# A change to a kernel

A Trainium2 kernel in raw Bass. Each change is traced through the code before it is run; then its result is given, and at the end why.

## The inputs

From the reference program:

~~~python
D_MODEL = 2048
BATCH = 1
SEQ = 256
DEPTH = 1
MEM_LEN = 256
NORM_EPS = 1e-6
DA_HEADS = 8
DA_QK_DIM = 64
DA_V_DIM = 2 * DA_QK_DIM
DA_WIDTH = DA_HEADS * DA_V_DIM
Q_BLOCK = 128
HG_HEADS = 8
HG_DK = 128
HG_DV = 128
HG_WIDTH = HG_HEADS * HG_DV
HG_CHUNK = 64
MIX_WIDTH = DA_WIDTH + HG_WIDTH
DA_Q_COLS = DA_HEADS * 2 * DA_QK_DIM
DA_K_COLS = DA_HEADS * 2 * DA_QK_DIM
DA_V_COLS = DA_WIDTH
HG_KEY_COLS = HG_HEADS * HG_DK
HG_VAL_COLS = HG_HEADS * HG_DV
IN_SIZES = (DA_Q_COLS, DA_K_COLS, DA_V_COLS, HG_KEY_COLS, HG_KEY_COLS, HG_VAL_COLS, HG_VAL_COLS)
IN_COLS = sum(IN_SIZES)
IN_SPLITS = tuple(int(v) for v in np.cumsum(IN_SIZES)[:-1])
REL_BUCKETS = 32
REL_MAX_DIST = 128
CX_HEADS = 4
CX_HEAD_DIM = 128
CX_WIDTH = CX_HEADS * CX_HEAD_DIM
FFN_HIDDEN = ((8 * D_MODEL // 3 + 255) // 256) * 256
POOL_WINDOWS = (2, 4, 8, 16)
POOL_GROUPS = 4
POOL_WIDTH = D_MODEL // 2
POOL_GROUP_DIM = POOL_WIDTH // POOL_GROUPS
GLA_HEADS = 4
GLA_KEY_DIM = D_MODEL // 2
def setup_inputs(seed=0):
    out = dict(first_inputs(seed))
    for name, value in second_inputs(seed + 1).items():
        if name != "x":
            out[name + "_2"] = value
    return out
def setup_inputs(seed=0):
    import zlib
    import numpy as np
    out = dict(_drawn_inputs(seed))
    spreads = {}
    factors = {'mix_post_g': 2.951,
     'cross_pre_g': 3.73,
     'cross_post_g': 10.401,
     'ffn_pre_g': 3.147,
     'ffn_post_g': 44.586,
     'da_subln_g': 3.522,
     'hg_onorm_g': 5.03,
     'b_gate_2': 11.634,
     'pool_scale_2': 125.068,
     'gla_norm_2': 154.625,
     'b_branch_gates_2': 64.0,
     'norm_ffn_post_2': 25.089,
     'norm_mix_pre_2': 4.238,
     'w_gate_up_2': 3.65,
     'norm_mix_post_2': 21.239}
    for name, (base, spread) in spreads.items():
        noise = np.random.default_rng([zlib.crc32(name.encode()), seed]).standard_normal(out[name].shape)
        drawn = base * np.exp(spread * noise) if base else spread * noise
        out[name] = __import__('jax').numpy.asarray(drawn.astype(out[name].dtype))
    for name, factor in factors.items():
        out[name] = (out[name] * factor).astype(out[name].dtype)
    return out
~~~

## The kernel

This version passes the check below. Parts that the changes do not touch are left out, as marked.

~~~python
from contextlib import ExitStack
import numpy as np
import concourse.bass as bass
from concourse import mybir
F32 = mybir.dt.float32
F32R = mybir.dt.float32r
U8 = mybir.dt.uint8
ACT = mybir.ActivationFunctionType
ALU = mybir.AluOpType
AXX = mybir.AxisListType.X
P = 128
D = 2048
T = 256
# ... lines 14 to 18 left out
GOFF = {n: sum(GCOLS[:i]) for i, n in enumerate(GAINS)}
# ... lines 20 to 31 left out
    dead = np.broadcast_to(np.where(m > 255, -1e30, 0.0).astype(np.float32), (8, 384))
    masks = [i[:, None] == i[None, :]]
    for L in LEVELS:
# ... lines 35 to 50 left out
        need = {}
# ... lines 52 to 61 left out
    def op(self, e, fn, after=(), inc=True):
# ... lines 63 to 67 left out
    def dma(self, e, name, out, in_, after=()):
        if name not in self.sem:
            self.sem[name] = self.ctx.enter_context(self.nc.semaphore("d_" + name))
            self.n[name] = 0
        self.wait(e, after)
        self.n[name] += 16
        self.q[e].append(("dma", lambda g: g.dma_start(out, in_), name))
        return (name, self.n[name])
# ... lines 76 to 85 left out
def build(nc, A, out, scratch):
    ctx = ExitStack()
    with ctx:
        Q = Queues(nc, ctx)
        def sb(name, shape, dt=F32):
# ... lines 91 to 94 left out
        RH = sb("RH", [P, NH, 1024], F32R)
        RL = sb("RL", [P, NH, 1024], F32R)
        AH, AL = sb("AH", [P, 16, T], F32R), sb("AL", [P, 16, T], F32R)
        BH, BL = sb("BH", [P, 16, T], F32R), sb("BL", [P, 16, T], F32R)
        X = sb("X", [P, 2, D])
# ... lines 100 to 102 left out
        MASK = sb("MASK", [P, 8, P], U8)
# ... lines 104 to 106 left out
        RR = sb("RR", [P, 1, T])
        PS = ctx.enter_context(nc.psum_tensor("PS", [P, 8, 512], F32))
        ident, flip = EYE[:, 0:P], EYE[:, P:2 * P]
        def U(k, n=1):
            return AR[:, k * 2048:(k + n) * 2048]
        def gcol(name, c=0):
            return GC[:, GOFF[name] + c:GOFF[name] + c + 1]
# ... lines 114 to 118 left out
        def act(o, i, f=ACT.Copy, scale=1.0, bias=0.0, accum=None, after=()):
            return Q.op("act", lambda g: g.activation(o, i, f, bias=bias, scale=scale, accum_out=accum), after)
        def tt(o, a, b, f, after=(), e="dve"):
            return Q.op(e, lambda g: g.tensor_tensor(o, a, b, f), after)
        def ts(o, a, s1, s2, f0, f1=None, after=(), e="dve"):
# ... lines 124 to 126 left out
        def stt(o, a, s, b, f0, f1, after=()):
            return Q.op("dve", lambda g: g.scalar_tensor_tensor(o, a, s, b, f0, f1), after)
        def red(o, i, f, after=(), negate=False):
            return Q.op("dve", lambda g: g.tensor_reduce(o, i, AXX, f, negate=negate), after)
        def cp(o, i, after=(), e="dve"):
            return Q.op(e, lambda g: g.tensor_copy(o, i), after)
        def mm(o, l, r, start, stop, after=(), inc=False):
            return Q.op("pe", lambda g: g.matmul(o, l, r, start=start, stop=stop, skip_group_check=True), after, inc)
        def tr(o, i, after=(), inc=False):
            return Q.op("pe", lambda g: g.transpose(o, i, ident), after, inc)
        def split(src, h, l, scale=None, after=()):
            if scale is None:
                t = act(h, src, after=after)
                return tt(l, src, h.bitcast(F32), ALU.subtract, [t])
            t = act(h, src, scale=scale, after=after)
            return stt(l, src, scale, h.bitcast(F32), ALU.mult, ALU.subtract, [t])
        def splits(parts, after=()):
# ... lines 144 to 148 left out
        def rsqrt(ss, n, k, after):
            a, b = stat(k), stat(k)
            t = ts(a, ss, 1.0 / n, EPS, ALU.mult, ALU.add, after)
            return b, tt(b, a, NEG[:, 0:k], ALU.pow, [t], "pool")
        free = {b: [] for b in range(8)}
        slots, groups = [], {}
        def group(name, w, k0, nk, c0, nc_=512):
            per = min(nk, 1024 // nc_)
            ids = []
            for k in range(k0, k0 + nk, per):
                src = w[k * P:(k + per) * P, c0:c0 + nc_].rearrange("(k p) n -> p k n", p=P)
                ids.append(len(slots))
# ... lines 161 to 169 stand in the diff
        group("cq", A["w_cq"][0], 0, 16, 0)
        group("ckv1", A["w_ckv"][0], 0, 16, 512)
        for j in range(4):
            group(f"co{j}", A["w_co"][0], 0, 4, 512 * j)
        PARTS = [(0, 4), (4, 8), (8, 11)]
        def ffn_groups(tag, wg, wu, wo):
            for p, (a, b) in enumerate(PARTS):
                for j in range(a, b):
                    group(f"{tag}g{j}", wg, 0, 16, 512 * j)
                    group(f"{tag}u{j}", wu, 0, 16, 512 * j)
# ... lines 180 to 188 stand in the diff
            group(f"P{j}", w_in2, 0, 16, 512 * j)
        for j in range(4):
            group(f"G0{j}", w_in2, 0, 16, 7184 + 512 * j)
        for j in range(4):
            group(f"ya{j}", A["w_branch_a_2"][0], 0, 8, 512 * j)
        for j in range(4):
            group(f"V{j}", w_in2, 0, 16, 3072 + 512 * j)
        for j in range(4):
            group(f"R{j}", w_in2, 0, 16, 5136 + 512 * j)
        for j in range(4):
            group(f"G1{j}", w_in2, 0, 16, 9232 + 512 * j)
# ... lines 200 to 203 left out
        ffn_groups("H", A["w_ffn_gate_2"][0], A["w_ffn_up_2"][0], A["w_ffn_down_2"][0])
        raw_read, lo_done, pe_done = [], [], []
# ... lines 206 to 208 left out
        def ensure(n):
            while len(lo_done) <= min(n, len(slots) - 1):
                i = len(lo_done)
                src, per, w = slots[i]
# ... lines 213 to 221 left out
        sides = []
        def pump():
            for s in list(sides):
                if next(s, "end") == "end":
                    sides.remove(s)
        def side(s):
            sides.append(s)
        def drain(s=None):
            while (s in sides) if s is not None else sides:
                pump()
        def run(name, H, L, feature, banks, after=(), ready=None):
            ids = groups[name]
            last = None
            first = list(after) + [free[b] for b in banks]
            k = 0
            for si in ids:
                ensure(si + LA)
                _, per, w = slots[si]
                h = si % NH
                hi = RH[:, h, 0:per * w].rearrange("p (k n) -> p k n", k=per)
                lo = RL[:, h, 0:per * w].rearrange("p (k n) -> p k n", k=per)
                need = first + [lo_done[si]]
                first = []
                for j in range(per):
                    s0 = k == 0
                    if ready:
                        while ready[k] is None:
# ... lines 249 to 255 stand in the diff
                            mm(o, lo[:, j, cs], H[:, k, :], s0 and c % 2 == 0, False, need)
                            need = []
                            mm(o, hi[:, j, cs], H[:, k, :], False, False)
                            last = mm(o, hi[:, j, cs], L[:, k, :], False, fin, inc=j == per - 1 and c == 3)
                    else:
                        for b in range(2):
                            o = PS[:, banks[b], 0:w]
                            bs = slice(b * P, b * P + P)
                            mm(o, L[:, k, bs], hi[:, j, :], s0, False, need)
                            need = []
                            mm(o, H[:, k, bs], lo[:, j, :], False, False)
                            last = mm(o, H[:, k, bs], hi[:, j, :], False, fin, inc=j == per - 1 and b == 1)
                    k += 1
                    if j == per - 1:
                        pe_done.append(last)
                    if per == 2 or j == per - 1:
                        pump()
            return last
        turn = [0]
        def unit(n=2):
            b = 2 * (turn[0] % n)
            turn[0] += 1
            return [b, b + 1]
        def flat(banks):
            return PS[:, banks[0]:banks[1] + 1, :].rearrange("p b n -> p (b n)")
# ... lines 281 to 285 left out
        MEM = U(4, 2).rearrange("p (b d) -> p b d", b=2)
# ... lines 287 to 290 left out
        def norm_t(src, src_toks, H, L, gain, banks, dst_free=()):
            done = []
# ... lines 293 to 305 left out
        row_ready, row_read, col = [], [], [None]
# ... lines 307 to 337 left out
        def rowed(o, banks, after, k=None):
            src = flat(banks).rearrange("p (c t) -> p c t", t=T)
            o = o.rearrange("p (c t) -> p c t", t=T)
            r = RR[:, 0:1, :].broadcast_to([P, 4, T])
            if k is None:
                t = tt(o, src, r, ALU.mult, list(after) + row_ready)
            else:
                t = stt(o, src, k, r, ALU.mult, ALU.mult, list(after) + row_ready)
            free[banks[0]] = free[banks[1]] = [t]
            row_read.append(t)
            return t
        def coled(o, banks, after):
            for b in range(2):
                t = act(o[:, b, :], PS[:, banks[b], 0:o.shape[2]], scale=col[0][:, b:b + 1], after=list(after) + row_ready)
            free[banks[0]] = free[banks[1]] = [t]
            return t
        def gain_rows(name, after):
            return Q.dma("pool", "gb", U(8), A[name].broadcast_to([P, D]), after)
        GB = U(8).rearrange("p (a n) -> p a n", a=1)
        def post_norm(M, mtoks, ssq):
# ... lines 358 to 360 left out
            res = []
# ... lines 362 to 366 left out
        def token_groups(names, H, L, M, ready, d_gb, m_free, junk):
            ssq = stat(8).rearrange("p (b c) -> p b c", b=2)
            toks, last = [], [[], []]
            for c, n in enumerate(names):
                bk = unit()
                t = run(n, H, L, False, bk, (), ready if c == 0 else None)
                cs = slice(c * 512, c * 512 + 512)
                w = [t] + m_free()
                sq = lambda b, after: act(junk[b], PS[:, bk[b], :], ACT.Square, accum=ssq[:, b, c:c + 1],
                                           after=after + last[b])
                mul = lambda b, after: tt(M[:, b, cs], PS[:, bk[b], :], GB[:, 0, cs], ALU.mult, after)
                t0, v1 = sq(0, w), mul(1, w + [d_gb])
                t1, v0 = sq(1, [v1]), mul(0, [t0])
                last = [[t0], [t1]]
                free[bk[0]], free[bk[1]] = [v0], [t1]
                toks += [t1, v0]
            return ssq, toks
        al = list(range(8))
        xr = norm_t(X, d_x, AH, AL, GOFF["mix_pre_g"], al)
        rg = start_row(X, d_x, SP4, 7)
        mem_ready = []
        def mem_side():
# ... lines 389 to 402 stand in the diff
                for c in range(2):
                    for blk in range(2):
                        cc = 2 * i + c
                        t = tr(PS[:, b, c * T + blk * P:c * T + blk * P + P], MEM[:, blk, cc * P:cc * P + P],
                               sc + [d_eye] + free[b], inc=c == 1 and blk == 1)
                yield
                gm = GOFF["mem_norm_g"] + 2 * i
                t = splits([(PS[:, b, c * T:c * T + T], BH[:, 2 * i + c, :], BL[:, 2 * i + c, :],
                             GC[:, gm + c:gm + c + 1]) for c in range(2)], [t, d_gc])
                free[b] = [t]
                mem_ready.append(t)
        BIAS = U(8).rearrange("p (h n) -> p h n", h=8)
        bias_ready, lam_ready, lb_ready = [], [], []
        neglam, lb, oml = stat(1), stat(8), stat(8)
        def bias_side():
# ... lines 418 to 427 left out
            t2 = tt(x[0], lg, lg, ALU.subtract, [d_gc])
# ... lines 429 to 434 left out
            t2 = act(x[0], x[0], ACT.Exp, after=[t2])
# ... lines 436 to 449 left out
            for c in range(2):
                for b in (6, 7):
                    j = 2 * c + b - 6
                    t = mm(PS[:, b, :], flip, U(3)[:, 512 * j:512 * j + 512], True, True, [d, d_eye] + free[b], inc=True)
                    t = act(U(8)[:, 512 * j:512 * j + 512], PS[:, b, :], after=[t, d_mask])
                    free[b] = [t]
                    ts_.append(t)
                yield
            bias_ready.extend(ts_)
        LAM0 = 0.8 - 0.6 * float(np.exp(0.0))
        bias_g = [bias_side()]
# ... lines 461 to 496 stand in the diff
            qv, kv = hv(U(0)), hv(U(1))
# ... lines 498 to 504 stand in the diff
            t0 = tt(S[:, :, 0:256], PS[:, 4:6, 0:256], Bh.broadcast_to([P, 2, 256]), ALU.add,
                    done + bias_ready + s_free[h % 2])
            t1 = tt(S[:, :, 256:384], PS[:, 4:6, 256:384], Bh[:, :, P:T].broadcast_to([P, 2, P]), ALU.add, done)
            free[4] = free[5] = [t0, t1]
            nm, l, rc = stat(4), stat(4), stat(4)
            t0 = red(nm[:, 0:2], S[:, :, 0:256], ALU.max, [t0], negate=True)
            t1 = red(nm[:, 2:4], S[:, :, 256:384], ALU.max, [t1], negate=True)
            e = []
            for m in range(2):
                for c, cs, t in ((m, slice(0, 256), t0), (2 + m, slice(256, 384), t1)):
                    e.append(act(S[:, m, cs], S[:, m, cs], ACT.Exp, bias=nm[:, c:c + 1], accum=l[:, c:c + 1], after=[t]))
            yield
            yield
            t = Q.op("dve", lambda g: g.reciprocal(rc, l), e)
            t = ts(rc.rearrange("p (a m) -> p a m", m=2)[:, :, 1], rc.rearrange("p (a m) -> p a m", m=2)[:, :, 1],
                   neglam, None, ALU.mult, after=[t] + lam_ready)
            a = []
            for c, cs in ((0, slice(0, 256)), (2, slice(256, 384))):
                t1 = ts(S[:, 1, cs], S[:, 1, cs], rc[:, c + 1:c + 2], None, ALU.mult, after=[t])
# ... lines 524 to 529 stand in the diff
            yield
            t = act(aT, PS[:, 6, 0:384], after=[t] + a_free[h % 2])
# ... lines 532 to 538 stand in the diff
            yield
            t = cp(ODA[:, :, h, :], PS[:, 7, 0:T].rearrange("p (b d) -> p b d", b=2), [t] + bias_ready)
# ... lines 541 to 585 stand in the diff
            def products(lhs, rhs, need):
                pos = 0
                toks = {}
                for u in range(nu):
                    for s in range(2):
                        bk, o = banks[pos // 4], (pos % 4) * P
                        for c in range(kc):
                            t = mm(PS[:, bk, o:o + P], blk(lhs, u, c, s), blk(rhs, u, c, s), pos % 4 == 0 and c == 0,
                                   c == kc - 1, need + free[bk], inc=pos % 4 == 3 and c == kc - 1)
# ... lines 595 to 598 left out
            def pick(toks, mi):
                for n, bk in enumerate(banks):
                    d = dst[:, 512 * n:512 * n + 512].rearrange("p (r t) -> p r t", t=P)
                    m = MASK[:, mi:mi + 1, :].broadcast_to([P, 4, P])
                    src = PS[:, bk, :].rearrange("p (r t) -> p r t", t=P)
# ... lines 604 to 607 left out
            for L in todo:
# ... lines 609 to 617 left out
                bv, ev, qv, kv = w(b), w(E), w(q), w(k)
# ... lines 619 to 622 left out
                if L < 64:
                    t0 = tt(ev[:, :, L:2 * L], bv[:, :, L:2 * L], ref, ALU.subtract, aft)
                elif L == 64:
                    t0 = cp(ev[:, :, L:2 * L], bv[:, :, L:2 * L], aft)
                else:
                    t2 = cp(ev[:, :, P:T], bv[:, :, P:T], aft)
                    t0 = tt(ev[:, :, P + 64:T], ev[:, :, P + 64:T], bv[:, :, P + 63:P + 64].broadcast_to([P, n, 64]),
                            ALU.add, [t2])
                    t1 = tt(ev[:, :, 0:64], ev[:, :, 0:64], bv[:, :, 63:64].broadcast_to([P, n, 64]), ALU.add, [t1])
                t = act(E, E, ACT.Exp, scale=escale, after=[t0, t1])
                yield
# ... lines 634 to 639 stand in the diff
                    yield
                    pick(toks, 1 + LEVELS.index(L))
                    yield
                    continue
                bk = banks[0]
                for u in range(nu):
                    for c in range(kc):
                        t = mm(PS[:, bk, u * P:u * P + P], blk(E, u, c, 0), blk(E, u, c, 1), u == 0 and c == 0,
                               c == kc - 1, [t0, t1] + free[bk], inc=u == nu - 1 and c == kc - 1)
                e_busy = [t]
                yield
                t = cp(cross, PS[:, bk, 0:nu * P], [t] + list(cross_free))
                free[bk] = [t]
# ... lines 653 to 679 stand in the diff
        for j in range(2):
            bk = unit()
            t = run(f"i{j}", AH, AL, False, bk)
            for h in heads:
# ... lines 684 to 700 stand in the diff
                b = 4 + i % 2
                for c in range(2):
                    for blk in range(2):
                        t = tr(PS[:, b, c * T + blk * P:c * T + blk * P + P], o[:, blk, 2 * i + c, :],
                               da_normed + free[b], inc=c == 1 and blk == 1)
                yield
                hl = slice(2 * i, 2 * i + 2)
                t = split(PS[:, b, :].rearrange("p (c t) -> p c t", c=2), AH[:, hl, :], AL[:, hl, :], subg,
# ... lines 709 to 766 stand in the diff
        xr = norm_t(X, xt, AH, AL, GOFF["cross_pre_g"], al, [pe_done[groups["wo3"][-1]]])
        rg = start_row(X, xt, SP4, 7)
        QX, PX, PT = U(7)[:, 0:1024], U(0).rearrange("p (n k) -> p n k", k=T), U(1)
        bk = unit()
        t = run("cq", AH, AL, True, bk, (), xr)
        drain(rg)
        t = rowed(QX, bk, [t] + norm_done, float(P) ** -0.5)
        t_qx, pts = t, []
        def cross():
            yield
            sc, ex = [], []
# ... lines 778 to 808 left out
        bk = unit()
        u = run("ckv1", BH, BL, False, bk)
        tvx = act(VX, PS[:, bk[0]:bk[1] + 1, :], after=[u] + lev_done)
        free[bk[0]] = free[bk[1]] = [tvx]
        drain()
# ... lines 814 to 825 left out
        d_gb = gain_rows("cross_post_g", mt)
        ssq, mt = token_groups([f"co{c}" for c in range(4)], BH, BL, M23, oxr, d_gb, lambda: row_ready, SQ)
        xt = post_norm(M23, mt, ssq)
        AH, AL, BH, BL = BH, BL, AH, AL
        xr = norm_t(X, xt, BH, BL, GOFF["ffn_pre_g"], al, [pe_done[groups["cq"][-1]]])
        rg = start_row(X, xt, SP4, 7)
        def ffn(tag, inH, inL, hidH, hidL, in_ready, post, x_toks, hid_free, rg, old_mt):
# ... lines 833 to 839 left out
            for p, (a, b) in enumerate(PARTS):
                hid = []
                for j in range(a, b):
                    g = unit(4)
                    tg_ = run(f"{tag}g{j}", inH, inL, True, g, (), in_ready if j == 0 else None)
                    drain(rg)
# ... lines 846 to 852 left out
                    hl = slice(4 * (j - a), 4 * (j - a) + 4)
# ... lines 854 to 858 left out
                for c in range(4):
                    bk = unit(4)
                    t = run(f"{tag}o{p}_{c}", hidH, hidL, False, bk, (), hid if c == 0 else None)
                    cs = slice(512 * c, 512 * c + 512)
                    src = PS[:, bk[0]:bk[1] + 1, :]
# ... lines 864 to 869 left out
                    if p == 2:
                        for k in range(2):
                            t = act(SQ[k], Fa[:, k, cs], ACT.Square, accum=ssq[:, k, c:c + 1],
                                    after=[acc[c]] + row_ready + mt[-2:])
                        mt += [t, tt(Fa[:, :, cs], Fa[:, :, cs], GB[:, :, cs].broadcast_to([P, 2, 512]), ALU.mult,
                                     [t, d], "pool" if c < 3 else "dve")]
                hid_free = [pe_done[-1]]
            return post_norm(Fa, mt, ssq), mt
        xt, mt = ffn("F", BH, BL, AH, AL, xr, "ffn_post_g", sum(xt, []), [pe_done[groups["co3"][-1]]], rg, mt)
        xr = norm_t(X, xt, BH, BL, GOFF["norm_mix_pre_2"], al, [pe_done[groups["Fu10"][-1]]])
        rg = start_row(X, xt, SP4, 7)
        old = sum(xt, []) + mt
        WP = U(8).rearrange("p (g k n) -> p g k n", g=4, k=2)
        d_wp = Q.dma("pool", "wp", WP, A["w_pool_2"][0].rearrange("g (k p) n -> p g k n", p=P), mt)
# ... lines 884 to 914 stand in the diff
            yield
            for j in range(2):
                a, m = [], []
                for c in range(4 * j, 4 * j + 4):
                    z = PS[:, 4 + c // 2, (c % 2) * T:(c % 2) * T + T]
                    cs = slice(c * T, c * T + T)
                    m.append(ts(G2[:, cs], z, gcol("b_gate_2", c), 0.0, ALU.add, ALU.min, zt + old))
                for c in range(4 * j, 4 * j + 4):
# ... lines 923 to 931 stand in the diff
                for k in range(2):
                    ks = slice(1024 * j + 512 * k, 1024 * j + 512 * k + 512)
                    g_ready[j].append(Q.op("dve", lambda g, ks=ks: g.tensor_tensor_scan(
                        G2[:, ks], SM[:, :], G2[:, ks], 0.0, ALU.mult, ALU.add), [t]))
                yield
# ... lines 937 to 942 stand in the diff
            tq.append(rowed(U(0)[:, 1024 * j:1024 * j + 1024], bk, [t] + old, 0.0625))
        ATT2 = SP4
        AX2 = SM
        att_zero = []
        def gla_levels(j):
            while gs in sides:
# ... lines 949 to 955 stand in the diff
                              ATT2[:, 512 * j:512 * j + 512], AX2[:, 256 * j:256 * j + 256], 2, 2, [6 + j], 0.0625,
# ... lines 957 to 970 stand in the diff
            src, prev = pv, tp + old + gu_free
            bufs = [s0, s1, s0, s1]
# ... lines 973 to 983 stand in the diff
            end = []
            for g, w in enumerate((2, 4, 8, 16)):
                s, cs = bufs[g], slice(2 * g, 2 * g + 2)
                cnt = early[:, 16 * g:16 * g + 16].unsqueeze(1).broadcast_to([P, 2, 16])
                a = tt(tmp, s[:, cs, 0:16], cnt, ALU.mult, res[g] + prev + end)
                b = stt(s[:, cs, :], s[:, cs, :], 1.0 / w, pv[:, cs, :], ALU.mult, ALU.subtract, [a])
                b = tt(s[:, cs, 0:16], tmp, pv[:, cs, 0:16], ALU.subtract, [b])
# ... lines 991 to 1009 left out
        for j in range(4):
            bk = unit()
            t = run(f"G0{j}", BH, BL, True, bk)
            if j == 2:
                drain(ps_)
# ... lines 1015 to 1025 left out
        for s in lev:
            drain(s)
        V2 = U(0, 2).rearrange("p (b n) -> p b n", b=2)
        tv = []
# ... lines 1030 to 1111 left out
        drain()
# ... lines 1113 to 1123 left out
        d_gb = gain_rows("norm_mix_post_2", ox_ready)
# ... lines 1125 to 1127 left out
        xr = norm_t(X, xt, AH, AL, GOFF["norm_ffn_pre_2"], al, [pe_done[groups["yb3"][-1]]])
        rg = start_row(X, xt, SP4, 7)
# ... lines 1130 to 1136 left out
        Q.wait("sp", ends)
# ... lines 1138 to 1169 left out
    A = {n: nc.dram_tensor("in_" + n, a.shape, mybir.dt.from_np(a.dtype), kind="ExternalInput").ap()
         for n, a in arrays.items()}
# ... lines 1172 to 1176 left out
~~~

## The check

Each version is built for the chip and then run in the instruction-level simulator with its race detector on. The run must end, and the outputs must be finite and agree with the reference within bounds. A version can fail by a data race, a semaphore race, a deadlock, NaN or inf, wrong values, a read of memory that it has not written, or a refusal by the build. The simulator fills memory that was never written with NaN and refuses most reads of bytes that still belong to an earlier tile. The race detector takes semaphore waits and drains, with what follows from them, as order. Queue order serves between TensorE's matmuls and transposes, except in the row-tile case below; on another engine it does not order a compute instruction's write after an earlier compute instruction's read, whatever the distance. It also counts as data races, when nothing orders them, two engines on one PSUM bank and 32-partition quadrant, reads included; two matmuls from different row tiles of one tiling mode into one bank and quadrant; and two Pool instructions in which different Q7 cores both read or both write the same 16 partitions, the cores being counted from each operand's start partition. A wait on an engine's compute instruction covers its earlier compute instructions. Most reads of SBUF or PSUM bytes last written under another tensor's name are refused, padding included.

## Change 1, to the kernel above

~~~diff
--- before.py
+++ after.py
@@ -161,9 +161,9 @@
                 slots.append((src, per, nc_))
             groups[name] = ids
         w_in, w_in2 = A["w_in"][0], A["w_in_2"][0]
-        for n, c in (("q", 0), ("k", 1024), ("v", 2048), ("f", 3072), ("qh", 4096), ("i", 5120), ("g", 6144)):
-            for j in range(2):
-                group(f"{n}{j}", w_in, 0, 16, c + 512 * j)
+        IN = {"q": 0, "k": 1024, "v": 2048, "f": 3072, "qh": 4096, "i": 5120, "g": 6144}
+        for n in ("q0", "k0", "v0", "q1", "k1", "v1", "f0", "qh0", "f1", "qh1", "i0", "i1", "g0", "g1"):
+            group(n, w_in, 0, 16, IN[n[:-1]] + 512 * int(n[-1]))
         group("ckv0", A["w_ckv"][0], 0, 16, 0)
         for j in range(4):
             group(f"wo{j}", A["w_out"][0], 0, 16, 512 * j)
@@ -180,9 +180,9 @@
                 for c in range(4):
                     group(f"{tag}o{p}_{c}", wo, 4 * a, 4 * (b - a), 512 * c)
         ffn_groups("F", A["w_ffn_in"][0][:, 0:FF], A["w_ffn_in"][0][:, FF:2 * FF], A["w_ffn_out"][0])
-        for j in range(2):
-            group(f"K{j}", w_in2, 0, 16, 2048 + 512 * j)
+        group("K0", w_in2, 0, 16, 2048)
         group("LR", w_in2, 0, 16, 5120, 16)
+        group("K1", w_in2, 0, 16, 2048 + 512)
         for j in range(2):
             group(f"Q{j}", w_in2, 0, 16, 1024 + 512 * j)
         for j in range(2):
@@ -249,7 +249,13 @@
                             pump()
                         need = need + [ready[k]]
                     fin = si == ids[-1] and j == per - 1
-                    if feature:
+                    if feature and w < P:
+                        o = PS[0:w, banks[0], 0:T]
+                        mm(o, lo[:, j, :], H[:, k, :], s0, False, need)
+                        need = []
+                        mm(o, hi[:, j, :], H[:, k, :], False, False)
+                        last = mm(o, hi[:, j, :], L[:, k, :], False, fin, inc=j == per - 1)
+                    elif feature:
                         for c in range(4):
                             o = PS[:, banks[c // 2], (c % 2) * T:(c % 2) * T + T]
                             cs = slice(c * P, c * P + P)
@@ -389,14 +395,18 @@
             ss = stat(2)
             for _ in range(4):
                 yield
-            sq = [act(U(6 + b), MEM[:, b, :], ACT.Square, accum=ss[:, b:b + 1], after=[d_mem]) for b in range(2)]
-            yield
+            sq = []
+            for b in range(2):
+                sq.append(act(U(6 + b), MEM[:, b, :], ACT.Square, accum=ss[:, b:b + 1], after=[d_mem]))
+                yield
+                yield
             r, t = rsqrt(ss, D, 2, sq)
             yield
             yield
             sc = []
             for b in range(2):
                 sc.append(act(MEM[:, b, :], MEM[:, b, :], scale=r[:, b:b + 1], after=[t] + sq))
+                yield
                 yield
             for i in range(8):
                 b = 4 + i % 2
@@ -461,36 +471,10 @@
         hv = lambda ap: ap.rearrange("p (h t) -> p h t", t=T)
         tq, tk, tv = [], [], []
         V = U(2).rearrange("p (b n) -> p b n", b=2)
-        for j in range(2):
-            bk = unit()
-            t = run(f"q{j}", AH, AL, True, bk, (), xr if j == 0 else None)
-            drain(rg)
-            if j == 0:
-                d_hot = Q.dma("sp", "hot", U(2)[0:32, 0:384], A["c_hot"])
-                d_dead = Q.dma("sp", "dead", U(2)[0:8, 384:768], A["c_dead"])
-                d_rel = Q.dma("sp", "rel", U(2)[0:32, 768:776], A["rel_bias"])
-                d_lam = Q.dma("sp", "lam", U(2)[:, 776:1032], A["lambdas"].broadcast_to([P, 256]))
-                d_mem = Q.dma("sp", "mem", MEM, A["mem"][0].rearrange("(b p) d -> p b d", p=P))
-                d_mask = Q.dma("sp", "mask", U(8)[:, 0:1024], A["c_mask"])
-                d_mask = cp(MASK[:, :, :].rearrange("p a b -> p (a b)"), U(8)[:, 0:1024], [d_mask])
-                side(bias_g[0])
-                side(mem_side())
-            tq.append(rowed(U(0)[:, 1024 * j:1024 * j + 1024], bk, [t], 0.125))
-        for j in range(2):
-            bk = unit()
-            t = run(f"k{j}", AH, AL, True, bk)
-            tk.append(rowed(U(1)[:, 1024 * j:1024 * j + 1024], bk, [t]))
-        for j in range(2):
-            bk = unit()
-            t = run(f"v{j}", AH, AL, False, bk)
-            for g_ in bias_g:
-                drain(g_)
-            tv.append(coled(V[:, :, 512 * j:512 * j + 512], bk, [t] + lam_ready + bias_ready))
-        drain()
         ODA = U(3).rearrange("p (b h d) -> p b h d", b=2, h=8)
-        s_free, a_free, oda = [list(mem_ready), list(mem_ready)], [list(row_ready), list(row_ready)], []
+        s_free, a_free, oda = [mem_ready, mem_ready], [row_ready, row_ready], []
         def da_head(h):
-            for _ in range(3 * h):
+            for _ in range((5, 4)[h // 4] * (h % 4)):
                 yield
             S = U(7)[:, 1024 * (h % 2):1024 * (h % 2) + 768].rearrange("p (m n) -> p m n", m=2)
             aT = SP4[:, 512 * (h % 2):512 * (h % 2) + 384]
@@ -498,7 +482,7 @@
             done = [None, None]
             for m in range(2):
                 r = slice(64 * m, 64 * m + 64)
-                mm(PS[:, 4 + m, 0:256], qv[r, h, P:T], kv[r, h, :], True, True, tq + tk + free[4 + m])
+                mm(PS[:, 4 + m, 0:256], qv[r, h, P:T], kv[r, h, :], True, True, [tq[h // 4], tk[h // 4]] + free[4 + m])
                 done[m] = mm(PS[:, 4 + m, 256:384], qv[r, h, 0:P], kv[r, h, 0:P], False, True, inc=True)
             yield
             Bh = BIAS[:, h:h + 1, :]
@@ -524,6 +508,7 @@
                 a.append(stt(S[:, 0, cs], S[:, 0, cs], rc[:, c:c + 1], S[:, 1, cs], ALU.mult, ALU.add, [t1]))
             yield
             yield
+            yield
             for c in range(3):
                 t = tr(PS[:, 6, c * P:c * P + P], S[:, 0, c * P:c * P + P], a + free[6], inc=c == 2)
             s_free[h % 2] = [t]
@@ -532,7 +517,7 @@
             free[6] = [t]
             yield
             vs = slice(h * P, h * P + P)
-            mm(PS[:, 7, P:T], aT[:, 0:P], V[:, 0, vs], True, False, [t] + tv + free[7])
+            mm(PS[:, 7, P:T], aT[:, 0:P], V[:, 0, vs], True, False, [t, tv[h // 4]] + free[7])
             mm(PS[:, 7, P:T], aT[:, P:T], V[:, 1, vs], False, True)
             t = mm(PS[:, 7, 0:P], aT[:, T:384], V[:, 0, vs], False, True, inc=True)
             a_free[h % 2] = [t]
@@ -541,45 +526,73 @@
             free[7] = [t]
             oda.append(t)
         heads = [da_head(h) for h in range(8)]
-        for s in heads:
-            side(s)
-        def head_norm(O, n, d, junk, after, junk_free):
-            Of = O.rearrange("p n d -> p (n d)")
-            t = act(junk, Of, ACT.Square, after=list(after) + list(junk_free))
+        def heads_go(half):
+            for h in range(4 * half, 4 * half + 4):
+                side(heads[h])
+        for j in range(2):
+            bk = unit()
+            t = run(f"q{j}", AH, AL, True, bk, (), xr if j == 0 else None)
+            if j == 0:
+                drain(rg)
+                d_hot = Q.dma("sp", "hot", U(2)[0:32, 0:384], A["c_hot"])
+                d_dead = Q.dma("sp", "dead", U(2)[0:8, 384:768], A["c_dead"])
+                d_rel = Q.dma("sp", "rel", U(2)[0:32, 768:776], A["rel_bias"])
+                d_lam = Q.dma("sp", "lam", U(2)[:, 776:1032], A["lambdas"].broadcast_to([P, 256]))
+                d_mem = Q.dma("sp", "mem", MEM, A["mem"][0].rearrange("(b p) d -> p b d", p=P))
+                d_mask = Q.dma("sp", "mask", U(8)[:, 0:1024], A["c_mask"])
+                d_mask = cp(MASK[:, :, :].rearrange("p a b -> p (a b)"), U(8)[:, 0:1024], [d_mask])
+                side(bias_g[0])
+                mg = mem_side()
+                side(mg)
+            tq.append(rowed(U(0)[:, 1024 * j:1024 * j + 1024], bk, [t], 0.125))
+            bk = unit()
+            t = run(f"k{j}", AH, AL, True, bk)
+            tk.append(rowed(U(1)[:, 1024 * j:1024 * j + 1024], bk, [t]))
+            bk = unit()
+            t = run(f"v{j}", AH, AL, False, bk)
+            drain(bias_g[0])
+            tv.append(coled(V[:, :, 512 * j:512 * j + 512], bk, [t] + lam_ready + bias_ready))
+            if j == 0:
+                while mg in sides:
+                    pump()
+                heads_go(0)
+        heads_go(1)
+        def head_norm(O, junk, after):
+            n, d = O.shape[1], O.shape[2]
+            t = act(junk, O.rearrange("p n d -> p (n d)"), ACT.Square, after=after)
             yield
             ss = stat(n)
             t = red(ss, junk.rearrange("p (n d) -> p n d", n=n), ALU.add, [t])
             r, t = rsqrt(ss, d, n, [t])
             yield
             yield
-            norm_done.append(tt(O, O, r.unsqueeze(2).broadcast_to([P, n, d]), ALU.mult, [t]))
+            h = n // 2
+            for c in (slice(0, h), slice(h, n)):
+                norm_done.append(tt(O[:, c, :], O[:, c, :], r[:, c].unsqueeze(2).broadcast_to([P, h, d]), ALU.mult, [t]))
         norm_done = []
-        tf, tqh, ti, tg = [], [], [], []
+        tf, tqh, ti, tg = [None, None], [], [], []
         KK, BB, QH, EE = U(4), U(5), U(6), U(7)
-        for j in range(2):
-            bk = unit()
-            t = run(f"f{j}", AH, AL, True, bk)
+        def f_side(j, t):
             cs = slice(1024 * j, 1024 * j + 1024)
-            t = rowed(KK[:, cs], bk, [t] + mem_ready)
             t = act(KK[:, cs], KK[:, cs], ACT.Sigmoid, after=[t])
+            yield
             fs = []
             for h in range(4):
                 hs = slice(1024 * j + T * h, 1024 * j + T * h + T)
                 c = 4 * j + h
                 fs.append(ts(KK[:, hs], KK[:, hs], oml[:, c:c + 1], lb[:, c:c + 1], ALU.mult, ALU.add, [t] + lb_ready))
             t = ts(BB[:, cs], KK[:, cs], 2.0 ** -62, None, ALU.max, after=fs)
+            yield
             t = act(BB[:, cs], BB[:, cs], ACT.Ln, after=[t])
             t2 = ts(KK[:, cs], KK[:, cs], -1.0, 1.0, ALU.mult, ALU.add, fs)
+            yield
+            yield
             sc = []
             for h in range(2):
                 hs = slice(1024 * j + 512 * h, 1024 * j + 512 * h + 512)
                 sc.append(Q.op("dve", lambda g, hs=hs: g.tensor_tensor_scan(BB[:, hs], SM[:, :], BB[:, hs], 0.0,
                                                                             ALU.mult, ALU.add), [t, t_sm]))
-            tf.append([t2] + sc)
-        for j in range(2):
-            bk = unit()
-            t = run(f"qh{j}", AH, AL, True, bk)
-            tqh.append(rowed(QH[:, 1024 * j:1024 * j + 1024], bk, [t] + mem_ready))
+            tf[j] = [t2] + sc
         def levels(todo, q, k, b, E, dst, cross, nu, kc, banks, escale, after, e_free, cross_free, cdone):
             blk = lambda ap, u, c, s: ap[:, (u * kc + c) * T + s * P:(u * kc + c) * T + s * P + P]
             e_busy = list(e_free)
@@ -634,6 +647,7 @@
                 t0 = tt(ev[:, :, L:2 * L], ev[:, :, L:2 * L], qv[:, :, L:2 * L], ALU.mult, [t], "pool")
                 t1 = tt(ev[:, :, 0:L], ev[:, :, 0:L], kv[:, :, 0:L], ALU.mult, [t])
                 yield
+                yield
                 if L < P:
                     toks = products(E, E, [t0, t1])
                     e_busy = list(toks.values())
@@ -653,27 +667,38 @@
                 cdone.append(t)
                 yield
         att, att_x = U(0), SP4
-        lev_done = []
-        att_zero = []
+        lev_done, lev_half, att_zero = [], [[], []], []
         def hg_levels(j, part):
-            while len(oda) < 8 or not norm_done:
+            while len(oda) < 8 or tf[j] is None:
                 yield
             if not att_zero:
                 att_zero.append(Q.op("pool", lambda g: g.memset(att, 0.0), [oda, s_free[0], s_free[1]]))
-            for _ in range(2 * part):
+            for _ in range(3 * part + 1):
                 yield
             cs = slice(1024 * j, 1024 * j + 1024)
+            done = lev_half[j]
             yield from levels(([128, 64, 32, 16], [0, 1, 2, 4, 8])[part], QH[:, cs], KK[:, cs], BB[:, cs],
                               (EE, U(8))[part][:, cs], att[:, cs], att_x[:, 512 * j:512 * j + 512],
-                              4, 1, [4 + 2 * j, 5 + 2 * j], 1.0, tqh + tf[j] + att_zero,
-                              [s_free[0], s_free[1]] + norm_done, [a_free[0], a_free[1]], lev_done)
+                              4, 1, [4 + 2 * j, 5 + 2 * j], 1.0, [tqh[j], tf[j]] + att_zero,
+                              [oda, s_free[0], s_free[1]], [a_free[0], a_free[1]], done)
+            lev_done.extend(done)
         def da_norm():
             while len(oda) < 8:
                 yield
-            yield from head_norm(U(3).rearrange("p (n d) -> p n d", d=P), 16, P, U(8), oda, oda)
-        lev = [hg_levels(j, part) for part in range(2) for j in range(2)]
-        for s in lev:
-            side(s)
+            for c in range(2):
+                yield from head_norm(U(3)[:, 1024 * c:1024 * c + 1024].rearrange("p (n d) -> p n d", d=P),
+                                     U(1)[:, 1024 * c:1024 * c + 1024], oda)
+        lev = [[hg_levels(j, part) for part in range(2)] for j in range(2)]
+        for j in range(2):
+            bk = unit()
+            t = run(f"f{j}", AH, AL, True, bk)
+            t = rowed(KK[:, 1024 * j:1024 * j + 1024], bk, [t] + mem_ready)
+            side(f_side(j, t))
+            bk = unit()
+            t = run(f"qh{j}", AH, AL, True, bk)
+            tqh.append(rowed(QH[:, 1024 * j:1024 * j + 1024], bk, [t] + mem_ready))
+            for s in lev[j]:
+                side(s)
         dn = da_norm()
         side(dn)
         VI = U(2).rearrange("p (b n) -> p b n", b=2)
@@ -684,17 +709,66 @@
                 drain(h)
             ti.append(coled(VI[:, :, 512 * j:512 * j + 512], bk, [t] + oda))
         GT = U(1)
+        mix_ready, a_free_tok = [None] * 16, []
+        hg_end, hg_normed = [], []
+        def hg_out(half):
+            while any(g in sides for g in lev[half]):
+                yield
+            av = att.rearrange("p (h b t) -> p h b t", h=8, b=2)
+            OHG = U(4)[:, 1024 * half:1024 * half + 1024].rearrange("p (b h d) -> p b h d", b=2, h=4)
+            o_t = []
+            for blk in range(2):
+                b = 6 + blk
+                for hh in range(4):
+                    h = 4 * half + hh
+                    o = PS[:, b, hh * P:hh * P + P]
+                    vs = slice(h * P, h * P + P)
+                    t = mm(o, av[:, h, blk, :], VI[:, blk, vs], hh == 0, blk == 0, lev_half[half] + ti + free[b],
+                           inc=hh == 3 and blk == 0)
+                    if blk:
+                        t = mm(o, att_x[:, h * P:h * P + P], VI[:, 0, vs], False, True, inc=hh == 3)
+                hg_end.append(t)
+                yield
+                t2 = cp(OHG[:, blk, :, :], PS[:, b, :].rearrange("p (h d) -> p h d", h=4), [t] + lev_half[half])
+                free[b] = [t2]
+                o_t.append(t2)
+            yield
+            n0 = len(norm_done)
+            yield from head_norm(U(4)[:, 1024 * half:1024 * half + 1024].rearrange("p (n d) -> p n d", d=P),
+                                 U(6)[:, 1024 * half:1024 * half + 1024], o_t + lev_half[half])
+            normed = norm_done[n0:]
+            hg_normed.extend(normed)
+            yield
+            while len(tg) < 2 or not a_free_tok:
+                yield
+            for i in range(2 * half, 2 * half + 2):
+                b = 6 + i % 2
+                for c in range(2):
+                    for blk in range(2):
+                        t = tr(PS[:, b, c * T + blk * P:c * T + blk * P + P], OHG[:, blk, 2 * (i % 2) + c, :],
+                               normed + free[b], inc=c == 1 and blk == 1)
+                yield
+                tmp = U(5)[:, 512 * i:512 * i + 512]
+                t = stt(tmp, PS[:, b, :], gcol("hg_onorm_g"), GT[:, 512 * i:512 * i + 512], ALU.mult, ALU.mult,
+                        [t] + tg + lev_half[half])
+                free[b] = [t]
+                hl = slice(8 + 2 * i, 10 + 2 * i)
+                mix_ready[8 + 2 * i] = mix_ready[9 + 2 * i] = split(
+                    tmp.rearrange("p (c t) -> p c t", c=2), AH[:, hl, :], AL[:, hl, :], None, [t] + a_free_tok)
+        for half in range(2):
+            side(hg_out(half))
         for j in range(2):
             bk = unit()
             t = run(f"g{j}", AH, AL, True, bk)
             gs_ = GT[:, 1024 * j:1024 * j + 1024]
-            tg.append(act(gs_, gs_, ACT.Silu, after=[rowed(gs_, bk, [t] + oda)]))
-        a_free_tok = [pe_done[-1]]
+            if j == 0:
+                drain(dn)
+            tg.append(act(gs_, gs_, ACT.Silu, after=[rowed(gs_, bk, [t] + oda + norm_done)]))
+        a_free_tok.append(pe_done[-1])
         drain(dn)
-        da_normed = [norm_done[-1]]
+        da_normed = list(norm_done)
         subg = stat(1)
         t_sub = ts(subg, gcol("da_subln_g"), 1.0 - LAM0, None, ALU.mult, after=[d_gc])
-        mix_ready = [None] * 16
         def da_out():
             o = U(3).rearrange("p (b h d) -> p b h d", b=2, h=8)
             for i in range(4):
@@ -709,58 +783,18 @@
                           [t, t_sub] + a_free_tok)
                 free[b] = [t]
                 mix_ready[2 * i] = mix_ready[2 * i + 1] = t
-        OHG = U(4).rearrange("p (b h d) -> p b h d", b=2, h=8)
-        hg_end = []
-        def hg_out():
-            while any(g in sides for g in lev):
-                yield
-            av = att.rearrange("p (h b t) -> p h b t", h=8, b=2)
-            o_t = []
-            for half in range(2):
-                for blk in range(2):
-                    b = 6 + blk
-                    for hh in range(4):
-                        h = 4 * half + hh
-                        o = PS[:, b, hh * P:hh * P + P]
-                        vs = slice(h * P, h * P + P)
-                        t = mm(o, av[:, h, blk, :], VI[:, blk, vs], hh == 0, blk == 0, lev_done + ti + free[b],
-                               inc=hh == 3 and blk == 0)
-                        if blk:
-                            t = mm(o, att_x[:, h * P:h * P + P], VI[:, 0, vs], False, True, inc=hh == 3)
-                    t2 = cp(OHG[:, blk, 4 * half:4 * half + 4, :],
-                            PS[:, b, :].rearrange("p (h d) -> p h d", h=4), [t] + lev_done)
-                    free[b] = [t2]
-                    o_t.append(t2)
-                    hg_end.append(t)
-                yield
-            yield from head_norm(U(4).rearrange("p (n d) -> p n d", d=P), 16, P, U(7), o_t, lev_done)
-            o = OHG
-            yield
-            for i in range(4):
-                b = 6 + i % 2
-                for c in range(2):
-                    for blk in range(2):
-                        t = tr(PS[:, b, c * T + blk * P:c * T + blk * P + P], o[:, blk, 2 * i + c, :],
-                               [norm_done[-1]] + free[b], inc=c == 1 and blk == 1)
-                yield
-                tmp = U(5)[:, 512 * i:512 * i + 512]
-                t = stt(tmp, PS[:, b, :], gcol("hg_onorm_g"), GT[:, 512 * i:512 * i + 512], ALU.mult, ALU.mult,
-                        [t] + tg + lev_done)
-                free[b] = [t]
-                hl = slice(8 + 2 * i, 10 + 2 * i)
-                mix_ready[8 + 2 * i] = mix_ready[9 + 2 * i] = split(
-                    tmp.rearrange("p (c t) -> p c t", c=2), AH[:, hl, :], AL[:, hl, :], None, [t] + a_free_tok)
         side(da_out())
-        side(hg_out())
         KT, VX = U(6)[:, 0:1024], U(6)[:, 1024:2048].rearrange("p (b n) -> p b n", b=2)
         bk = unit()
         t = run("ckv0", BH, BL, True, bk, mem_ready)
-        for s in lev:
+        for s in lev[0] + lev[1]:
             drain(s)
-        tkx = act(KT, flat(bk), after=[t] + lev_done)
+        while not hg_normed:
+            pump()
+        tkx = act(KT, flat(bk), after=[t] + lev_done + hg_normed)
         free[bk[0]] = free[bk[1]] = [tkx]
         M23 = U(2, 2).rearrange("p (b d) -> p b d", b=2)
-        d_gb = gain_rows("mix_post_g", norm_done + lev_done)
+        d_gb = gain_rows("mix_post_g", lev_done)
         SQ = [SP4[:, 0:512], SP4[:, 512:1024]]
         ssq, mt = token_groups([f"wo{c}" for c in range(4)], AH, AL, M23, mix_ready, d_gb, lambda: hg_end + mix_ready, SQ)
         xt = post_norm(M23, mt, ssq)
@@ -884,31 +918,26 @@
         GU = U(6)[0:16, 0:1024]
         d_gu = Q.dma("pool", "gu", GU, A["w_gate_up_2"][0], old)
         tk, tq = [], []
-        for j in range(2):
-            bk = unit()
-            t = run(f"K{j}", BH, BL, True, bk, (), xr if j == 0 else None)
+        def k_group(j, ready):
+            bk = unit()
+            t = run(f"K{j}", BH, BL, True, bk, (), ready)
             drain(rg)
             tk.append(rowed(U(1)[:, 1024 * j:1024 * j + 1024], bk, [t] + old))
+        k_group(0, xr)
         bk = unit()
-        t = run("LR", BH, BL, False, bk)
-        GL = U(5)[:, 0:32 + T]
-        glr = GL[:, 0:32].rearrange("p (b n) -> p b n", b=2)
-        t = coled(glr, bk, [t] + old)
+        t = run("LR", BH, BL, True, bk)
+        GL = U(5)[0:16, 0:T]
+        t_glr = tt(GL, PS[0:16, bk[0], 0:T], RR[0:16, 0, :], ALU.mult, [t] + old + row_ready)
+        free[bk[0]] = [t_glr]
+        row_read.append(t_glr)
         G2 = U(2)
         g_ready = [[], []]
-        t_glr = t
         def gate_side():
-            yield
-            for blk in range(2):
-                t = tr(PS[0:16, 4, blk * P:blk * P + P], glr[:, blk, :], [t_glr] + free[4], inc=blk == 1)
-            yield
-            t = cp(GL[0:16, 32:32 + T], PS[0:16, 4, 0:T], [t])
-            free[4] = [t]
             yield
             zt = []
             for c in range(8):
-                u = mm(PS[:, 4 + c // 2, (c % 2) * T:(c % 2) * T + T], GU[:, c * P:c * P + P], GL[0:16, 32:32 + T],
-                       c % 2 == 0, True, [t, d_gu] + free[4 + c // 2], inc=c % 2 == 1)
+                u = mm(PS[:, 4 + c // 2, (c % 2) * T:(c % 2) * T + T], GU[:, c * P:c * P + P], GL,
+                       c % 2 == 0, True, [t_glr, d_gu] + free[4 + c // 2], inc=c % 2 == 1)
                 if c % 2:
                     zt.append(u)
             gu_free.append(u)
@@ -923,9 +952,12 @@
                     z = PS[:, 4 + c // 2, (c % 2) * T:(c % 2) * T + T]
                     a.append(act(U(4)[:, c * T:c * T + T], z, ACT.Abs, bias=gcol("b_gate_2", c), after=m + old))
                     free[4 + c // 2] = [a[-1]]
+                yield
                 hs = slice(1024 * j, 1024 * j + 1024)
                 t = act(U(4)[:, hs], U(4)[:, hs], ACT.Exp, scale=-1.0, after=a)
+                yield
                 t = act(U(4)[:, hs], U(4)[:, hs], ACT.Ln, bias=1.0, after=[t])
+                yield
                 yield
                 t = tt(G2[:, hs], G2[:, hs], U(4)[:, hs], ALU.subtract, [t] + m)
                 u4_free.append(t)
@@ -937,6 +969,7 @@
         u4_free, gu_free, lev_done = [], [], []
         gs = gate_side()
         side(gs)
+        k_group(1, None)
         for j in range(2):
             bk = unit()
             t = run(f"Q{j}", BH, BL, True, bk)
@@ -949,7 +982,7 @@
                 yield
             if not att_zero:
                 att_zero.append(Q.op("pool", lambda g: g.memset(ATT2, 0.0), old + row_ready))
-            for _ in range(2 * j):
+            for _ in range(3 * j):
                 yield
             cs = slice(1024 * j, 1024 * j + 1024)
             yield from levels([0, 1, 2, 4, 8, 16, 32, 64, 128], U(0)[:, cs], U(1)[:, cs], G2[:, cs], U(3)[:, cs],
@@ -957,14 +990,14 @@
                               tq + tk + g_ready[j] + att_zero, old, g_ready, lev_done)
         PP, S0, S1 = U(4), U(5), U(7)
         tp = []
+        lev = [gla_levels(0), gla_levels(1)]
+        for s in lev:
+            side(s)
         for j in range(2):
             bk = unit()
             t = run(f"P{j}", BH, BL, True, bk)
             drain(gs)
             tp.append(rowed(PP[:, 1024 * j:1024 * j + 1024], bk, [t] + u4_free))
-        lev = [gla_levels(0), gla_levels(1)]
-        for s in lev:
-            side(s)
         pool_ready, pool_end = [], []
         def pool_side():
             pv, s0, s1 = hv(PP), hv(S0), hv(S1)
@@ -973,11 +1006,14 @@
             res = []
             for g, w in enumerate((2, 4, 8, 16)):
                 sh, c0, dst = w // 2, 2 * g, bufs[g]
-                a = tt(dst[:, c0:8, sh:T], src[:, c0:8, sh:T], src[:, c0:8, 0:T - sh], ALU.add, prev)
-                b = cp(dst[:, c0:8, 0:sh], src[:, c0:8, 0:sh], prev)
-                src, prev = dst, [a, b]
-                res.append([a, b])
-                yield
+                done = []
+                for c in range(c0, 8, 2):
+                    cs = slice(c, c + 2)
+                    done.append(tt(dst[:, cs, sh:T], src[:, cs, sh:T], src[:, cs, 0:T - sh], ALU.add, prev, "pool"))
+                    done.append(cp(dst[:, cs, 0:sh], src[:, cs, 0:sh], prev))
+                    yield
+                src, prev = dst, done
+                res.append(done)
             tmp = stat(32).rearrange("p (c t) -> p c t", c=2)
             early = EYE[:, 256:320]
             wt = []
~~~

### Trace

1. Hunks in diff order.
- Weight groups reordered: q0,k0,v0,q1,k1,v1,f0,qh0,f1,qh1,i0,i1,g0,g1. LR moves between K0 and K1.
- `run`: new branch for `w < P`, output `PS[0:w, banks[0], 0:T]`.
- `mem_side`: more yields (U(4..7), banks 4,5).
- Heads: stagger 5 or 4, half-wise tokens, one more yield, `heads_go(half)` between projections.
- `head_norm`: halved multiply. `f_side` becomes a side generator and fills `tf[j]`.
- `levels`: one more yield. `hg_levels` gets offset `3*part + 1` and `lev_half`.
- `hg_out(half)`: two generators, banks 6 and 7, U(4), U(5), U(6).
- KT waits on `hg_normed`; LR result goes straight to `U(5)[0:16, 0:T]`; `gate_side` loses its transposes; GLA sides start before P.
- `pool_side`: adds on the Pool engine in chunk pairs.

2. Stream order. Execution is q0,k0,v0,q1,k1,v1, then f0,qh0,f1,qh1, then i and g, then ckv0. This equals the slot order, so `ensure` and the `pe_done` indices stay aligned. K0, LR, K1, Q0 agree likewise.

3. New `run` branch. For LR, `per = min(16, 1024 // 16) = 16`, so there is one slot. Stationary is [128,16], moving is [128,256], output is 16 partitions by 256 fp32 in one bank. `start` is true only on the first matmul, and `inc` comes at j = 15, which `pe_done.append(last)` takes. The reader `tt(GL, PS[0:16, bk[0], 0:T], RR[0:16, 0, :], ...)` waits on `t`, `old` and `row_ready`, and has a single PSUM input. Operands are legal and the layout is already feature-major, so dropping the transposes is consistent.

4. Heads. Does head 0 read V, Q or K too early? It needs `tq[0]`, `tk[0]`, `tv[0]`, and heads 0..3 cover columns 0..1023 of U(0) and U(1) and 0..511 of each V block. Banks 4,5 were used by `mem_side`, but `while mg in sides: pump()` finishes it before `heads_go(0)`. `mem_ready` is complete by then, so `s_free` holds its tokens at first use.

5. Head stagger. Counting a head's steps: scores at 0, S written at 1, transposes and `s_free` at 6, aT written at 7, bank 7 matmul at 8, ODA copy at 9. Head h+2 writes S at 10+1 or 8+1, after step 6. Neighbours touch bank 6 at 6 and 11 or 10, with `free[6] = [t]` set at 7. Heads 0..3 end at step 24, and q1,k1,v1 give 3 * 16 = 48 pumps, so they are done before `heads_go(1)`. The orders hold.

6. Levels of one half. Visible yields give five steps per L: exp, multiply, empty, products, pick. Part 0 issues its matmuls at steps 4, 9, 14, 19 and picks one later. Part 1 begins at 4; the L = 0 lines are left out, so its exact steps are not established. The printed offset of 3 against a period of 5 does not itself show a clash.

7. When does `lev[1]` end? It is sided after qh1, and `tf[1]` is set by the fifth pump of qh1. The runs i0 and i1 give 32 pumps. Part 1 takes 1 + 3 steps, then L = 0, then 4 * 5 = 20, so it ends near pump 29 for a four-step L = 0. The end may shift by what is left out, but falls at the latest a few pumps into g0.

8. `hg_out` first stage. Both generators are sided together after i1. Each does: `b = 6 + blk`, matmuls with `free[b]`, `yield`, then `cp(OHG...)` and `free[b] = [t2]`. If `lev[1]` is gone at g0's first pump, `hg_out(0)` traces bank 6 matmuls and yields; in the same `pump`, `hg_out(1)` traces its own bank 6 matmuls with the same old `free[6]`. The copy of half 0 is traced only on the next pump. This depends on step 7's count, so a place independent of it is worth checking.

9. `hg_out` second stage. After `head_norm` each generator stops at `while len(tg) < 2 or not a_free_tok: yield`. g0 and g1 give 32 pumps; products and norm of a half need about ten, so both generators stand in this loop when g1 ends. `tg` reaches length 2 and then `a_free_tok.append(pe_done[-1])` runs, with no pump between them. `drain(dn)` pumps nothing if `dn` has already ended; otherwise it too serves both generators in the same pump. Both therefore leave the loop in one pump.

10. That pump by hand. `hg_out(0)`: i = 0, `b = 6 + 0 = 6`, four transposes over PS[:, 6, 0:512], waiting `normed + free[6]`, then yield. `hg_out(1)`: i = 2, `b = 6 + 2 % 2 = 6`, four transposes over the same 512 columns, waiting on its own `normed` and the same `free[6]`. Next pump: `hg_out(0)` traces `stt(tmp, PS[:, b, :], ...)` on VectorE, waiting on its fourth transpose, and only now sets `free[6]`.

11. Is anything ordering that `stt` before the second four transposes? They stand earlier in the PE queue than any wait on it. Their waits are norms and an older bank release. The `stt` waits only on the PE count of half 0's last transpose, after which PE proceeds. So a TensorE write and a VectorE read of bank 6, all quadrants, are unordered. The Trainium skill's PSUM page says that two engines on one bank and quadrant at once collide rather than arbitrate. The values would also be half 1's data under half 0's name. Bank 7 repeats it with i = 1 and i = 3.

12. Could `free` close it elsewhere? `pump` serves `list(sides)` in turn with no lock, and `free[6]` is a plain list changed only after the read is traced. The removed single `hg_out` ran i = 0..3 sequentially, so each i found its bank released; that sequencing has gone.

13. Remaining places. `da_out` uses banks 4,5, apart from these. U(6) as norm junk follows `lev_half[half]`, the half's own readers of QH, and KT waits for `hg_normed`; `while not hg_normed: pump()` leaves only half 0 assured by its condition, but both advance together. GLA sides wait for `gs`, and P writes U(4) after `u4_free`. In `pool_side`, g = 2 rewrites s0[4:8] after g = 1's full `done` list, and g = 3 writes s1[6:8] after g = 2's; disjoint columns between Pool and VectorE hold.

14. Weighing. The shared use of bank 6 in step 10 is met on every trace and rests on printed lines; step 8 is the same fault one stage earlier and probably occurs first. No circular wait appears, and the misread data are finite. The race detector is expected to report an unordered PE write against a VectorE read in PSUM bank 6.

Verdict before the run: it fails with a data race (chance of passing: 4 in 100).

### Result

The version failed with a data race.

~~~text
PsumBankConflict: PSUM bank conflict (core 0): DVE READ(PS) and the earlier PE WRITE(PS) both use PSUM bank 6, partitions 0-31, and nothing orders them: the earlier instruction is PE instruction #2227 and engine DVE is only synchronized with PE instructions through #2223.
Prior Instruction I-11337 :  PE Matmult out=[dt.float32@PS_set+3456:[[4096, 128], [1, 128]]] in=[dt.float32@AR_set+4992:[[18432, 128], [1, 128]], dt.float32@AR_set+1792:[[18432, 128], [1, 128]]] start_tensor_calc=False stop_tensor_calc=True tile_size=(128, 128) tile_position=(0, 0)  update:S[s_pe]++1
Current Instruction I-6221 : DVE TensorCopy wait:S[s_pe]>=185 out=[dt.float32@AR_set+8192:[[18432, 128], [1, 512]]] in=[dt.float32@PS_set+3072:[[4096, 128], [1, 512]]]  update:S[s_dve]++1
~~~

## Trying a fix

Step 8 found it: the copy to AR+8192, `OHG` of half 0, waits through PE #2223, while #2227 is half 1's fourth product, in bank 6 at PS+3456. Step 10 repeats it. Each half needs its own bank, and half 0 must await `lev[1]`, which uses 6 and 7.

~~~diff
--- before.py
+++ after.py
@@ -713,5 +713,5 @@
         hg_end, hg_normed = [], []
         def hg_out(half):
-            while any(g in sides for g in lev[half]):
+            while any(g in sides for g in lev[0] + lev[1]):
                 yield
             av = att.rearrange("p (h b t) -> p h b t", h=8, b=2)
@@ -719,5 +719,5 @@
             o_t = []
             for blk in range(2):
-                b = 6 + blk
+                b = 6 + half
                 for hh in range(4):
                     h = 4 * half + hh
@@ -743,5 +743,5 @@
                 yield
             for i in range(2 * half, 2 * half + 2):
-                b = 6 + i % 2
+                b = 6 + half
                 for c in range(2):
                     for blk in range(2):
~~~

Half 0 keeps bank 6 and half 1 bank 7 in both stages. Within one generator the reader is traced and `free[b]` set before the next write, so every write waits for it. `da_out` keeps banks 4 and 5, and no space is added. The wait on both level lists adds no cycle. The remaining risk is a later fault in the gate or pool parts that this one hid; their printed waits look complete. Chance of passing: 77 in 100.

The patched version passed the check.

The run confirms separate banks as a cure; the patched version was not run on a chip. "Each half needs its own bank" is stricter than the rule: an order within one bank also serves. The wait on `lev[1]` was not needed for this fault: PE #2223 and #2227, four apart, show that one `pump` served both halves, with `lev[1]` already gone. It guards bank 6 should the pump counts move; no run tested it alone. Given up: alternating banks within a half and any start of half 0 during `lev[1]`. Both parts of `hg_levels` still share `[4 + 2 * j, 5 + 2 * j]`, parted by pump counts.

## Why change 1 failed

The deciding rule, in the message and on the Trainium skill's PSUM page: two engines on one bank and quadrant need an order. By that page an overlap on a chip raises `PSUM_COLLISION` and corrupts reads, and half 1's matmuls may overwrite half 0's products before the copy has read them. The fault is one that a chip can meet, not only the check (not run). Before the change one generator ran the halves in turn and set `free[b]` before the bank's next use.

The trace in hindsight. The forecast was right, and step 8 decided it; step 14 placed it as probably first. Step 7's end near pump 29 recounts (4 + 4 + 20 steps, ended by the 29th pump), but rested on a guessed four-step L = 0, since those lines are left out; the message settles that both level sets had ended by the pump in which half 0 issued its first products. The later transposes over bank 6 in steps 9 to 11 follow from the printed lines, but no run shows them; the patched version lacks that fault, through `b = 6 + half`. In step 11 the `stt` does not wait only on its transpose: its list is `[t] + tg + lev_half[half]`, but the added tokens are no later than the transposes of half 1 and order nothing there. The points of step 13 on U(6), the separate `da_out` side and `pool_side` are covered by the simulator pass of the patched version, which leaves those lines as they were.

To carry over. When one sequential generator is split into two that are pumped together, check each PSUM bank both use: if the reader and the `free` update come after a `yield`, the second generator can take the bank with a stale release. Separate banks cure it, and so does a release that is traced before the other generator's write.
